# A change to a kernel

A Trainium2 kernel in raw Bass. Each change is traced through the code before it is run; then its result is given, and at the end why.

## The inputs

From the reference program:

~~~python
D_MODEL = 1024
BATCH = 1
SEQ = 256
DEPTH = 2
N_META = 16
EPS = 1e-6
SSD_D_INNER = 2 * D_MODEL
SSD_HEAD_DIM = 64
SSD_HEADS = SSD_D_INNER // SSD_HEAD_DIM
SSD_GROUPS = 8
SSD_HPG = SSD_HEADS // SSD_GROUPS
SSD_STATE = 128
SSD_CONV = 4
SSD_CHUNK = 128
SSD_CONV_DIM = SSD_D_INNER + 2 * SSD_GROUPS * SSD_STATE
SSD_IN_DIM = SSD_D_INNER + SSD_CONV_DIM + SSD_HEADS
MLA_HEADS = 16
MLA_NOPE = 64
MLA_ROPE = 32
MLA_V = 64
MLA_QK = MLA_NOPE + MLA_ROPE
MLA_Q_RANK = 384
MLA_KV_RANK = 256
MLA_IN_DIM = MLA_Q_RANK + MLA_KV_RANK + MLA_ROPE
ROPE_THETA = 10000.0
ATTN_BLOCK = 128
D_FF = 4 * D_MODEL
N_SSD_LAYERS = (DEPTH + 1) // 2
N_MLA_LAYERS = DEPTH // 2
N_MEM = 256
RMS_EPS = 1e-6
N_SUBNORMS = 6
ML_HEADS = 4
ML_QK_DIM = D_MODEL // 2 // ML_HEADS
ML_V_DIM = D_MODEL // ML_HEADS
ML_CHUNK = 64
ML_GATE_CAP = 15.0
ML_IN_WIDTH = 2 * ML_HEADS * ML_QK_DIM + 2 * D_MODEL + 2 * ML_HEADS
SB_HEADS = 16
SB_HEAD_DIM = D_MODEL // SB_HEADS
SB_BLOCK = 128
XA_HEADS = 4
def setup_inputs(seed=0):
    out = dict(first_inputs(seed))
    for name, value in second_inputs(seed + 1).items():
        if name != "x":
            out[name + "_2"] = value
    return out
def setup_inputs(seed=0):
    import zlib
    import numpy as np
    out = dict(_drawn_inputs(seed))
    spreads = {}
    factors = {'ssd_norm': 2.672,
     'mla_q_a_norm': 8.0,
     'mla_kv_a_norm': 8.0,
     'mla_q_norm': 8.0,
     'mla_k_norm': 8.0,
     'mem_norm_gain_2': 28.159,
     'ml_head_gain_2': 51.136,
     'norm_gains_2': 4.818}
    for name, (base, spread) in spreads.items():
        noise = np.random.default_rng([zlib.crc32(name.encode()), seed]).standard_normal(out[name].shape)
        drawn = base * np.exp(spread * noise) if base else spread * noise
        out[name] = __import__('jax').numpy.asarray(drawn.astype(out[name].dtype))
    for name, factor in factors.items():
        out[name] = (out[name] * factor).astype(out[name].dtype)
    return out
~~~

## The kernel

This version passes the check below. Parts that the changes do not touch are left out, as marked.

~~~python
from contextlib import ExitStack
import concourse.bass as bass
from concourse import mybir
ALU = mybir.AluOpType
ACT = mybir.ActivationFunctionType
AX = mybir.AxisListType
F32 = mybir.dt.float32
F32R = mybir.dt.float32r
T1 = 272
T2 = 256
NMETA = 16
TILES = [(0, 16), (16, 128), (144, 128)]
LATENT = (3, 4, 5, 0, 1, 2)
QUART = [(0, 6), (6, 6), (12, 5), (17, 5)]
LOGS = "natural_log_exp_and_others"
EXPS = "exp_and_others"
COLS = {}
_at = 0
# ... lines 19 to 25 stand in the diff
    COLS[_n] = (_at, _w)
    _at += _w
NCOL = _at
NFIRST = COLS["ntge"][0]
KC = {
    "dt": 8, "ssd": 8, "ssdo": 8, "up0": 8, "down0": 8, "up1": 8, "down1": 8,
    "mlain": 8, "wqb": 3, "wk": 2, "wv": 8, "mlao": 8,
    "gate": 8, "mlin": 8, "mlo": 8, "sbqkv": 8, "sbo": 8,
    "xq0": 8, "xkv0": 8, "xo0": 8, "xq1": 8, "xkv1": 8, "xo1": 8, "gu0": 8, "gu1": 8,
# ... lines 35 to 73 left out
NORMS = {"mix0": ("lnmix", 0, 0, T1), "mlp0": ("lnmlp", 0, 0, T1), "mla": ("lnmix", 1, 0, T1),
         "mlp1": ("lnmlp", 1, NMETA, T2), "ml": ("ng", 0, NMETA, T2), "xa0": ("ng", 2, NMETA, T2),
         "ffn0": ("ng", 4, NMETA, T2), "sb": ("ng", 6, NMETA, T2), "xa1": ("ng", 8, NMETA, T2),
# ... lines 77 to 91 left out
    def then_inc(self, sem, n):
        return self
class Queue:
    def __init__(self, eng):
        self.eng, self.seen, self.i, self.fed, self.tab, self.root = eng, {}, 0, 0, "", None
    def wait_ge(self, sem, n):
        if self.eng is None:
            return
        assert n >= 1, sem.name
        if self.seen.get(sem.name, 0) < n:
            self.seen[sem.name] = n
            self.eng.wait_ge(sem, n)
# ... lines 104 to 108 left out
    def matmul(self, o, l, r, start, stop, skip=False):
        return self.eng.matmul(o, l, r, start=start, stop=stop, skip_group_check=skip) if self.eng else Nothing()
    def transpose(self, o, i, ident):
        return self.eng.transpose(o, i, ident) if self.eng else Nothing()
    def activation(self, o, i, f, scale=1.0, bias=0.0, accum=None):
        if self.eng is None:
            return Nothing()
        if accum is None:
            return self.eng.activation(o, i, f, bias=bias, scale=scale)
        return self.eng.activation(o, i, f, bias=bias, scale=scale, accum_out=accum)
# ... lines 119 to 143 left out
    def mset(self, o, v):
        return self.eng.memset(o, v) if self.eng else Nothing()
    def dma(self, o, i):
        return self.eng.dma_start(o, i) if self.eng else Nothing()
def bc(ap, n):
    return ap.unsqueeze(1).broadcast_to([ap.shape[0], n, ap.shape[1]])
def bl(ap, n):
    return ap.unsqueeze(2).broadcast_to([ap.shape[0], ap.shape[1], n])
def build_program(nc, cpack, xin, memin, W, out):
    with ExitStack() as ctx:
        def sb(name, shape, dt=F32):
            return ctx.enter_context(nc.sbuf_tensor(name, shape, dt))
# ... lines 156 to 158 left out
        def sig(name):
            sigs.append(Sig(sem(name)))
            return sigs[-1]
        cp = sb("cp", [128, NCOL])
        def cc(name, i=0, w=None, p0=0, p1=128):
            a, full = COLS[name]
            return cp[p0:p1, a + i:a + i + (full - i if w is None else w)]
        X = sb("X", [128, 8, T1])
        HNH = sb("HNH", [128, 8, T1], F32R)
        HNL = sb("HNL", [128, 8, T1], F32R)
        ASH = sb("ASH", [128, 16, T1], F32R)
        ASL = sb("ASL", [128, 16, T1], F32R)
        RAW = sb("RAW", [128, NRAW, 1024])
        WH = sb("WH", [128, NWS, 1024], F32R)
        WL = sb("WL", [128, NWS, 1024], F32R)
        SCR = sb("SCR", [128, 16128])
        Rbuf = sb("Rbuf", [128, 6, T1])
        SQ = sb("SQ", [128, 8, T1])
        TMP = sb("TMP", [128, 8, T1])
        MX2 = sb("MX2", [128, 16])
        RM = sb("RM", [128, T2])
        banks = [ctx.enter_context(nc.psum_tensor(f"pb{i}", [128, 512], F32)) for i in range(8)]
        SUMS = banks[7]
# ... lines 182 to 184 left out
        at = [0]
# ... lines 186 to 210 left out
        def act_split(q, i):
            while q.fed < min(i + LEAD + 1, len(PLAN)):
# ... lines 213 to 218 left out
                q.activation(WH[:, j % NWS, 0:n], RAW[:, j % NRAW, 0:n], ACT.Copy).then_inc(*hi(j))
# ... lines 220 to 294 left out
        def pe_product(q, key, k, T, free):
# ... lines 296 to 305 left out
            t = q.matmul(SUMS[:, 0:T], cc("ones"), SQ[:, slot, 0:T], k == 0, k == last)
# ... lines 307 to 318 left out
        def pool_pair(q, key, c, T):
            if c % 2 and c < 6:
                q.wait_ge(*square[key, c])
                q.tt(SQ[:, c - 1, 0:T], SQ[:, c - 1, 0:T], SQ[:, c, 0:T], ALU.add).then_inc(*pair(key, c // 2))
        def act_square(q, key, c, a, T, ready):
            q.wait_ge(*ready)
            q.activation(SQ[:, c, 0:T], a, ACT.Square).then_inc(*square(key, c))
        def act_table(q, key, r, T, D, free=None, eps=None):
# ... lines 327 to 330 left out
            q.activation(r, SUMS[0:r.shape[0], 0:T], ACT.Ln, 1.0 / D,
# ... lines 332 to 345 left out
        def act_norm(q, key, c, ready, free, d=None):
# ... lines 347 to 351 left out
            q.activation(HNH[:, c, 0:T] if d is None else d, x, ACT.Copy, cc(gname, gi * 8 + c, 1)).then_inc(*high(key, c))
# ... lines 353 to 359 left out
        def act_part(q, tag, c, dst, src, free, *ready, scale=1.0):
# ... lines 361 to 364 left out
            q.activation(dst, src, ACT.Copy, scale).then_inc(*ah(tag, c))
# ... lines 366 to 377 left out
        aex = carve(1)
        cbm = carve(2, 128)
        xdt = carve(2, 256)
        xdd = carve(2, 256)
        btk = carve(2, 128)
        EE = carve(2, 512)
        CE = carve(512)
        STA = carve(2, 256)
# ... lines 386 to 391 stand in the diff
        dtp = sig("dt_pe")
        ident, tap, tanh, silu = sig("conv_base"), sig("conv_tap"), sig("tanh"), sig("silu")
        prep_b, prep_a = sig("prep_b"), sig("prep_a")
        cbd, xdtd, xddd, btkd = sig("cb_masked"), sig("xdt"), sig("xdd"), sig("bt")
        cex, cem = sig("c_decay"), sig("c_scaled")
        rel, dexp, weighed = sig("decay_relu"), sig("decay_exp"), sig("weighed")
        yps, sps = sig("y_ps"), sig("state_ps")
        sta0, stv, sta1 = sig("state0"), sig("state1_decayed"), sig("state1")
# ... lines 400 to 419 left out
        def pe_dt_core(q, k):
            b = banks[3]
            if k == 0:
                q.wait_ge(*dtd["adt"])
                for i, (o, L) in enumerate(TILES):
                    q.transpose(b[0:L, 64 * i:64 * i + 32], dtT[0:32, 0, o:o + L], cc("ident", 0, 32, 0, 32))
                    t = q.transpose(b[0:L, 64 * i + 32:64 * i + 64], dtT[0:32, 5, o:o + L], cc("ident", 0, 32, 0, 32))
# ... lines 427 to 433 left out
        def pe_prepare(q, g, i):
# ... lines 435 to 445 left out
            q.transpose(b[0:L, 128:256], G[:, 0, o:o + L], cc("ident"))
            t = q.transpose(b[0:L, 256:384], G[:, 1, o:o + L], cc("ident"))
            if i < 2:
                t = q.transpose(b[0:L, 384:512], G[:, 2, o:o + L], cc("ident"))
# ... lines 450 to 453 left out
            for h in range(4):
                t = q.matmul(a[:, 128 * h:128 * h + L], DSEL[:, 4 * g + h:4 * g + h + 1].broadcast_to([64, 128]),
                             ACS[:, o:o + L], True, True)
            t.then_inc(*prep_a(g, i))
        def pe_apply(q, g, i):
            o, L, z = ssd_tile(g, i)
            yb, sbk = banks[5], banks[6]
# ... lines 461 to 471 left out
                t = q.matmul(o_, xdt[0:L, z, 64 * h:64 * h + 64], E4[0:L, h, 0:L], True, i == 0)
                if i:
                    t = q.matmul(o_, STA[:, i - 1, 64 * h:64 * h + 64], CE[:, 128 * h:128 * h + 128], False, True)
            t.then_inc(*yps(g, i))
            if i < 2:
                if i:
                    q.wait_ge(*sta0[g])
                elif g:
# ... lines 480 to 486 stand in the diff
                q.wait_ge(*square[key, c])
                t = q.matmul(SUMS[:, 0:T], cc("ones"), SQ[:, 2 * s + c, 0:T], c == 0, c == 1)
            t.then_inc(*summed(key))
        def pe_ssd_core(q, g, k):
            if k == 1:
                pe_prepare(q, g, 0)
            elif k == 2:
                pe_prepare(q, g, 1)
# ... lines 495 to 554 left out
        def act_dt_core(q, k):
            b = banks[3]
            q.wait_ge(*dtp[k])
            if k == 0:
                for i, (o, L) in enumerate(TILES):
                    q.activation(adk[0:L, i, :], b[0:L, 64 * i + 32:64 * i + 64], ACT.Copy)
                    t = q.activation(dtk[0:L, i, :], b[0:L, 64 * i:64 * i + 32], ACT.Copy)
                t.then_inc(*dta("tok"))
                q.activation(DSEL[:, :], cc("dsel", 0, 32, 0, 64), ACT.Copy).then_inc(*aca("selectors"))
                q.wait_ge(*acd["scanned", 2])
                q.activation(ACS[0:32, :], dtT[0:32, 3, :], ACT.Copy).then_inc(*aca("high"))
            else:
                for i, (o, L) in enumerate(TILES):
                    q.activation(acs[0:L, i, :], b[0:L, 64 * i:64 * i + 32], ACT.Copy).then_inc(*dta("acs", i))
                q.activation(dec[:, :], b[:, 96:128], ACT.Exp).then_inc(*dta("dec"))
                for i in range(2):
                    L = TILES[i][1]
                    q.wait_ge(*dtd["to_end", i])
                    q.activation(dte[0:L, i, :], dte[0:L, i, :], ACT.Exp).then_inc(*dta("dte", i))
        def act_prepare(q, g, i):
            o, L, z = ssd_tile(g, i)
            b, a = banks[3], banks[4]
            E4 = EE[:, z, :].rearrange("p (h l) -> p h l", h=4)
            A4 = a[:, :].rearrange("p (h l) -> p h l", h=4)
            if i < 2:
# ... lines 580 to 585 stand in the diff
                p = (g, 1) if i == 2 else (g - 1, 2)
                if p[0] >= 0:
                    q.wait_ge(*yps[p])
                q.activation(CE[:, :], a[:, :], ACT.Exp).then_inc(*cex(g, i))
            p = before(g, i, 2)
            if p is not None:
                q.wait_ge(*yps[p])
            for h in range(4):
                t = q.activation(E4[0:L, h, 0:L], A4[0:L, h, 0:L], ACT.Relu, -1.0, acs[0:L, i, 4 * g + h:4 * g + h + 1])
# ... lines 595 to 597 left out
        def act_ssd_core(q, g, k):
# ... lines 599 to 604 left out
            elif k == 3:
                q.wait_ge(*sps[g, 0])
# ... lines 607 to 609 left out
                q.activation(STA[:, 0, :], banks[6][:, 0:256], ACT.Copy).then_inc(*sta0(g))
            elif k == 5:
                act_prepare(q, g, 2)
            elif k == 9:
                for c in range(2):
                    q.wait_ge(*gated[g])
                    q.activation(SQ[:, 2 * s + c, 0:T1], YB[:, s, c, :], ACT.Square).then_inc(*square(key, c))
# ... lines 617 to 633 left out
        def act_normed(q, c):
            q.wait_ge(*xn[c])
            q.activation(HNH[:, c, 0:T1], SQ[:, c, 0:T1], ACT.Copy, cc("lnmix", c, 1)).then_inc(*nh(c))
        def act_ssd(q):
# ... lines 638 to 645 left out
            for n in range(48):
                act_block(q, "ssd", 0, n, T1)
                if n % 6 < 4:
# ... lines 649 to 653 left out
                    q.activation(TMP[:, n % 3, 0:T1], ssd_source(n), ACT.Identity, cc("convw", 96 + ch, 1),
                                 cc("convb", ch, 1)).then_inc(*ident(n))
# ... lines 656 to 710 left out
        def dve_prepare(q, g, i):
# ... lines 712 to 718 left out
            xd = xdt[0:L, z, :].rearrange("p (h d) -> p h d", h=4)
            if p is not None:
                q.wait_ge(*yps[p])
                if p[1] < 2:
                    q.wait_ge(*xddd[p])
            q.tt(xd, b[0:L, 128:384].rearrange("p (h d) -> p h d", h=4), bl(dtk[0:L, i, 4 * g:4 * g + 4], 64),
                 ALU.mult).then_inc(*xdtd(g, i))
            if i < 2:
                q.wait_ge(*xdtd[g, i])
# ... lines 728 to 733 stand in the diff
            o, L, z = ssd_tile(g, i)
            E4 = EE[:, z, :].rearrange("p (h l) -> p h l", h=4)
            q.wait_ge(*dexp[g, i])
            q.wait_ge(*cbd[g, i])
            q.tt(E4[0:L, :, 0:L], E4[0:L, :, 0:L], bc(cbm[0:L, z, 0:L], 4), ALU.mult).then_inc(*weighed(g, i))
        def dve_take(q, g, i):
            o, L, z = ssd_tile(g, i)
            G, y = G6[:, g % 3], YB[:, g % 2]
            if i == 1:
# ... lines 743 to 749 left out
                q.wait_ge(*sps[g, 1])
# ... lines 751 to 759 left out
        def dve_ssd_core(q, g, k):
# ... lines 761 to 781 left out
            elif k == 12:
                dve_newton(q, key, row(RG0 + s, T1), SUMS[:, 0:T1], 256, rough[key])
# ... lines 784 to 799 left out
        def dve_taps(q, n):
            if n % 6 < 4:
                q.wait_ge(*ident[n])
# ... lines 803 to 808 left out
        def dve_normed(q, c):
            q.wait_ge(*rms["mix0"])
            q.wait_ge(*summed["mix0"])
            q.tt(SQ[:, c, 0:T1], X[:, c, 0:T1], row(RST, T1), ALU.mult).then_inc(*xn(c))
        def dve_normed_low(q, c):
            q.wait_ge(*nh[c])
            q.stt(HNL[:, c, 0:T1], SQ[:, c, 0:T1], cc("lnmix", c, 1), HNH[:, c, 0:T1].bitcast(F32), ALU.mult,
# ... lines 816 to 822 left out
        def dve_ssd(q):
# ... lines 824 to 826 left out
            dve_newton(q, "mix0", row(RST, T1), SUMS[:, 0:T1], 1024, rough["mix0"])
# ... lines 828 to 858 left out
            for n in range(56, 61):
                for g, k in ssd_cores(n):
                    dve_ssd_core(q, g, k)
            for m in range(8):
                dve_x(q, "ssdo", 1, m, evd[AT["ssdo", 0, m]])
                if m:
                    dve_norm(q, "mlp0", m - 1)
        def pool_ssd(q):
# ... lines 867 to 872 stand in the diff
                        i = 1 if k == 2 else 2
                        o, L = TILES[i]
                        C4 = CE[:, :].rearrange("p (h l) -> p h l", h=4)
                        q.wait_ge(*cex[g, i])
                        q.tt(C4, C4, bc(G6[:, g % 3, 3, o:o + L], 4), ALU.mult).then_inc(*cem(g, i))
            for m in range(8):
                pool_pair(q, "mlp0", m, T1)
        r2 = sig("r_squared")
# ... lines 881 to 924 left out
        def dve_mlp(q, l, nxt):
            key, T = f"mlp{l}", MT[l]
            for kind, q4 in mlp_order():
                for m in range(8):
                    if kind == "up":
# ... lines 930 to 933 left out
                        if n == 0:
                            r = row(RST, T)
                            dve_newton(q, key, r, SUMS[:, 0:T], 1024, rough[key])
# ... lines 937 to 970 left out
        at[0] = 0
        ql = carve(5, T1)
        kpr = carve(2, T1)
        Kt = carve(16, T1)
        vtk = carve(2, 1024)
        vmt = carve(8, 128)
        Qt = carve(2, 512)
        RC = carve(8)
        RK = carve(2, T1)
        PP = carve(2, 832)
        PT1 = carve(2, 512)
# ... lines 982 to 989 stand in the diff
        IDR = sb("IDR", [128, 128], F32R)
        CMR = sb("CMR", [128, 128], F32R)
        QSQ = SQ[:, 0:4, :].rearrange("p a b -> p (a b)")[:, 0:1024].rearrange("p (a b) -> p a b", b=512)
        SC = 96 ** -0.5
        maskr = sig("mask_rounded")
        rc, rcs = sig("latent_rms"), sig("latent_sums")
# ... lines 996 to 1001 stand in the diff
        csum, qss, lnq, rq, rh = sig("q_sums"), sig("q_ss"), sig("q_ln"), sig("q_rough"), sig("q_root")
        bk, kw = sig("k_root_ps"), sig("k_weighed")
        score, mxd, mbd, ex = sig("scores"), sig("row_max"), sig("max_scaled"), sig("p_exp")
        rsd, nrm = sig("sum_recip"), sig("p_normed")
        tp1, tp2, pt1, pt2 = sig("p_tps"), sig("p_tps_rest"), sig("p_copied"), sig("p_copied_rest")
        pv = sig("pv_ps")
        QTILES = (16, 144)
        SEGS = ((272, 144), (0, 272))
# ... lines 1010 to 1013 left out
        def pe_kv_roots(q):
            q.wait_ge(*rms["mla"])
            for c in range(2):
                q.wait_ge(*square["kv", c])
                t = q.matmul(SUMS[:, 0:T1], cc("ones"), SQ[:, 3 + c, 0:T1], c == 0, c == 1)
# ... lines 1019 to 1021 left out
            for n in range(3):
                for c in range(2):
                    a = SQ[:, 3 + c, QTILES[n - 1]:QTILES[n - 1] + 128] if n else SQM[:, c, :]
                    t = q.matmul(banks[5][:, 2 + n:3 + n], a, cc("i256"), c == 0, c == 1)
            t.then_inc(*rcs("kv"))
        def pe_q_roots(q):
            q.wait_ge(*rms["col", "kv"])
            for n in range(2):
                for j in range(3):
                    q.wait_ge(*square["q", j])
                    t = q.matmul(banks[5][:, n:n + 1], SQ[:, 5 + j, QTILES[n]:QTILES[n] + 128], cc("i384"), j == 0, j == 2)
            t.then_inc(*rcs("q"))
        def pe_ksum(q, c):
# ... lines 1035 to 1041 stand in the diff
            for k in range(2):
                q.wait_ge(*al["meta", k])
                q.wait_ge(*lo[(i0, i1)[k]])
            for v in range(6):
                n, f = divmod(v, 2)
                o = banks[VBANK[v]][0:128 if n else 32, :]
                if v > 2:
                    q.wait_ge(*vev[v - 3])
                elif v == 2:
# ... lines 1051 to 1093 left out
                    t = q.matmul(banks[3][:, 500 + c:501 + c],
                                 QSQ[0:96, p % 2, 256 * e + 128 * n:256 * e + 128 * n + 128], cc("ones", 0, 1, 0, 96),
                                 True, True)
                if p and e == 0:
                    pe_key_root(q, 2 * p)
            t.then_inc(*csum(p))
        def pe_key_root(q, h):
            if h:
                q.wait_ge(*kw[h - 1])
# ... lines 1103 to 1109 stand in the diff
            q.wait_ge(*qd[p])
            q.wait_ge(*qss[p])
            q.wait_ge(*kw[h])
            if p:
                q.wait_ge(*ex[h - 2])
            else:
                q.wait_ge(*vev[3])
            for n, (c0, w) in enumerate(SEGS):
                o = 256 * e + 128 * n
# ... lines 1119 to 1127 left out
        def pe_transposed(q, p):
# ... lines 1129 to 1134 left out
            for e in range(2):
                for n in range(2):
                    c = p_columns(e, n, 0)
                    t = q.transpose(banks[5][:, 256 * e + 128 * n:256 * e + 128 * n + 128], P[:, c:c + 128], cc("ident"))
            t.then_inc(*tp1(p))
        def pe_transposed_rest(q, p):
# ... lines 1141 to 1143 left out
            for e in range(2):
                c = p_columns(e, 1, 128)
                q.transpose(banks[6][:, 128 * e:128 * e + 128], P[:, c:c + 128], cc("ident"))
            for n in range(2):
                c = p_columns(1, n, -32)
                t = q.transpose(banks[6][0:32, 256 + 128 * n:384 + 128 * n], P[:, c:c + 32], cc("ident"))
            t.then_inc(*tp2(p))
        def pe_outputs(q, p):
            o = banks[7]
            if p:
                q.wait_ge(*al["o", p - 1])
            else:
                q.wait_ge(*rkd["sums"])
# ... lines 1157 to 1163 stand in the diff
                         False, True)
            for e in range(2):
                vc = 128 * p + 64 * e
                t = q.matmul(o[64 * e:64 * e + 64, 128:256], vtk[:, 1, vc:vc + 64], PT2[:, p % 2, 128 * e:128 * e + 128],
                             False, True, True)
            t.then_inc(*pv(p))
        def pe_mla(q):
            xs = hn_chunks("mla")
            for n, j in enumerate(LATENT):
# ... lines 1173 to 1231 left out
        def act_lat(q, j):
            act_part(q, "lat", j, ASH[:, j, 0:T1], ql[:, j, :], use[AT["down0", 2, 7]], evd[AT["mlain", 0, j]],
                     scale=cc("qan", j, 1) if j < 3 else cc("kvan", j - 3, 1))
            if j > 2:
                m = ql[:, j, 0:16].unsqueeze(1).broadcast_to([128, 2, 16])
                act_part(q, "meta", j - 3, LMH[:, j - 3, :].rearrange("p (a b) -> p a b", b=16), m, None,
                         scale=cc("kvan", j - 3, 1))
                q.activation(SQM[:, j - 3, :].rearrange("p (a b) -> p a b", b=16),
                             ql[:, j, 0:16].unsqueeze(1).broadcast_to([128, 8, 16]), ACT.Square)
            key, c, s = ("q", j, 5 + j) if j < 3 else ("kv", j - 3, j)
            q.activation(SQ[:, s, 0:T1], ql[:, j, :], ACT.Square).then_inc(*square(key, c))
# ... lines 1243 to 1263 left out
                                 M[:, 8 + c:9 + c])
            a.then_inc(*ex(2 * p + e))
        def act_transposed(q, p):
            q.wait_ge(*tp1[p])
            if p > 1:
                q.wait_ge(*pv[p - 2])
            q.activation(PT1[:, p % 2, :], banks[5][:, :], ACT.Copy).then_inc(*pt1(p))
        def act_transposed_rest(q, p):
            q.wait_ge(*tp2[p])
# ... lines 1273 to 1278 stand in the diff
            q.wait_ge(*qss[p])
            q.activation(r[:, 4:8], r[:, 0:4], ACT.Ln, 1.0 / 96, cc("eps")).then_inc(*lnq(p))
            q.wait_ge(*lnq[p])
            q.activation(r[:, 4:8], r[:, 4:8], ACT.Exp, -0.5).then_inc(*rq(p))
        def act_out(q, p):
            act_part(q, "o", p, ASH[:, 8 + p, 0:T2], banks[7][:, 0:256], use[AT["down0", 3, 7]], pv[p])
        def act_mla(q):
# ... lines 1286 to 1292 stand in the diff
                    act_table(q, "mla", row(RST, T1), T1, 1024, r2[0])
                if j < 5:
                    act_lat(q, j)
                else:
                    q.wait_ge(*evd[AT["mlain", 0, 5]])
                    q.activation(kpr[64:96, 1, :], kpr[64:96, 0, :], ACT.Square).then_inc(*ksq(0))
                if n == 3:
                    act_table(q, "kv", row(RKV, T1), T1, 256)
                    act_columns(q, "kv", 2, 3)
            for c in range(8):
# ... lines 1303 to 1306 left out
                q.activation(Kt[0:64, 2 * c + 1, :], b[64:128, :], ACT.Copy)
                if c > 2:
                    q.wait_ge(*ksp[c - 3])
                q.activation(SQ[:, c % 3, 0:T1], b, ACT.Square).then_inc(*eva(i))
# ... lines 1311 to 1320 left out
            q.activation(RKP[0:16, :], RK[0:16, 1, :], ACT.Copy).then_inc(*rka("high"))
# ... lines 1322 to 1351 left out
        def dve_low_lat(q, j):
# ... lines 1353 to 1355 left out
            if j > 2:
                q.wait_ge(*ah["meta", j - 3])
                q.stt(LML[:, j - 3, :].rearrange("p (a b) -> p a b", b=16),
                      ql[:, j, 0:16].unsqueeze(1).broadcast_to([128, 2, 16]), cc("kvan", j - 3, 1),
                      LMH[:, j - 3, :].bitcast(F32).rearrange("p (a b) -> p a b", b=16), ALU.mult,
                      ALU.subtract).then_inc(*al("meta", j - 3))
        def dve_rope_keys(q, k):
            v = TMP[64:96, 0, 0:T1]
            w = TMP[64:128, 1, 0:T1]
            if k == 0:
                q.wait_ge(*rms["kv"])
                q.stt(w, SUMS[64:128, 0:T1], 256 * 1e-6, row(RKV, T1)[64:128, :], ALU.add, ALU.mult).then_inc(*kpe("inverse"))
# ... lines 1368 to 1380 left out
                q.wait_ge(*kpe["twice"])
                q.wait_ge(*kpe["inverse"])
                q.stt(kpr[64:128, 1, :], kpr[64:128, 1, :], 1.0 / 256, w, ALU.mult, ALU.mult).then_inc(*kpe("scaled"))
        def dve_columns(q, key, c0, n):
            dve_newton(q, ("col", key), RC[:, c0:c0 + n], banks[5][:, c0:c0 + n], 1, rough["col", key])
        def dve_value(q, v):
            n, f = divmod(v, 2)
            b = banks[VBANK[v]]
# ... lines 1389 to 1394 stand in the diff
                q.ts(vtk[:, n - 1, 512 * f:512 * f + 512], b[:, :], RC[:, 2 + n:3 + n], ALU.mult).then_inc(*vev(v))
        def dve_query(q, p):
            q.wait_ge(*use[AT["wqb", 0, 2 * p + 1]])
            if p > 1:
                q.wait_ge(*score[2 * p - 3])
            q.stt(Qt[:, p % 2, :].rearrange("p (e t) -> p e t", e=2),
                  banks[p % 2][:, :].rearrange("p (e t) -> p e t", e=2), cc("qn"), bc(cc("cs", NMETA, T2), 2),
                  ALU.mult, ALU.mult).then_inc(*qd(p))
        def dve_weigh_key(q, h):
            q.wait_ge(*kfill[h // 2])
            q.wait_ge(*bk[h])
# ... lines 1406 to 1439 left out
        def dve_mla(q):
            dve_norm(q, "mla", 7)
            R = row(RST, T1)
            for n, j in enumerate(LATENT):
                i, b = dve_block(q, "mlain", 0, j, T1)
                if n == 0:
                    dve_newton(q, "mla", R, SUMS[:, 0:T1], 1024, rough["mla"])
                    q.wait_ge(*rms["mla"])
                if n == 4:
                    dve_newton(q, "kv", row(RKV, T1), SUMS[:, 0:T1], 256, rough["kv"])
# ... lines 1450 to 1476 left out
            q.tt(RK[0:16, 1, :], RK[0:16, 1, :], SUMS[0:16, 0:T1], ALU.mult).then_inc(*rkd("sums"))
# ... lines 1478 to 1487 left out
            q.tt(RKP[32:48, :], RK[0:16, 1, :], RKP[0:16, :].bitcast(F32), ALU.subtract).then_inc(*rkd("low"))
# ... lines 1489 to 1518 left out
            dve_out(q, 7)
            for m in range(8):
                i, b = dve_block(q, "mlao", 0, m, T2)
                q.wait_ge(*use[i])
                q.wait_ge(*xadd[0, 3, m])
                q.tt(X[:, m, NMETA:T1], X[:, m, NMETA:T1], b, ALU.add).then_inc(*evd(i))
                if m == 0:
                    dve_split(q, i + 2)
                else:
# ... lines 1528 to 1533 stand in the diff
                q.copy(Kt[64:128, 2 * p:2 * p + 2, :], bc(kpr[64:128, 1, :], 2)).then_inc(*kfill(p))
            q.wait_ge(*kfill[7])
            for p in range(8):
                P = PP[:, p % 2, :]
                r = MX[:, p % 2, 12:16].rearrange("p (e n) -> p n e", n=2)
                q.wait_ge(*rsd[p])
                for n, (c0, w) in enumerate(SEGS):
                    d = P[:, 288 * n:288 * n + 2 * w].rearrange("p (e k) -> p e k", e=2)
# ... lines 1542 to 1545 left out
        at[0] = 0
# ... lines 1547 to 1555 left out
        NEXT = {"mlo": "xa0", "xo0": "ffn0", "fd0": "sb", "sbo": "xa1", "xo1": "ffn1", "fd1": None}
        GAIN = {"mlo": 1, "xo0": 3, "fd0": 5, "sbo": 7, "xo1": 9, "fd1": 11}
        HNFREE = {"xa0": ("mlin", 0, 23), "ffn0": ("xq0", 0, 7), "sb": ("gu0", 0, 43), "xa1": ("sbqkv", 0, 23),
                  "ffn1": ("xq1", 0, 7)}
        LAST = {"ml": ("down1", 3, 7), "xa0": ("mlin", 0, 23), "ffn0": ("xq0", 0, 7), "sb": ("fd0_5", 1, 7),
# ... lines 1561 to 1618 left out
        def act_fill_end(q, kind, l, m):
            if kind == "k":
# ... lines 1621 to 1624 left out
                q.activation(KM[:, m, :], bank_of(i)[:, 0:T2], ACT.Copy).then_inc(*eva(i))
# ... lines 1626 to 1630 left out
            for t in range(2):
                q.activation(VM[:, t, 256 * m:256 * m + 256], bank_of(i + t)[:, 0:256], ACT.Copy).then_inc(*eva(i + t))
# ... lines 1633 to 1668 left out
        def pe_warm(q, n):
            for i in range(n):
                q.matmul(banks[4][:, 0:256], cc("ones"), cc("m384", 0, 256), True, True)
# ... lines 1672 to 1714 left out
        def dve_post_norm(q, post):
# ... lines 1716 to 1719 left out
            dve_newton(q, post, r, SUMS[:, 0:T2], 1024, rough[post])
# ... lines 1721 to 1757 left out
            dve_part(q, tag, c, ASL[:, c0 + c, 0:T2], MR[:, c, :], ASH[:, c0 + c, 0:T2])
        at[0] = base
        gt = carve(6, T2)
        KQ = carve(2, 2, T2)
        vtk2 = carve(2, 2, 256)
        RT = carve(2)
        wkt = carve(2, 4)
        E3 = carve(2, 384)
        EBm = carve(2, T2)
# ... lines 1767 to 1772 stand in the diff
        de, ee, em, eb, dm = sig("log_d"), sig("d_exp"), sig("d_masked"), sig("floor_exp"), sig("d_scored")
        ab, mxn, dsq, hg, hgo = sig("den_abs"), sig("den_max"), sig("den_squared"), sig("h_normed"), sig("h_gated")
        def ml_cores(n):
            return [(h, n - 6 * h - 6) for h in range(4) if n - 6 * h - 6 in (0, 2, 3, 4, 5)]
        def pe_gate_core(q, k):
            if k == 1:
                q.wait_ge(*rms["ml"])
                for t in range(2):
                    mm = q.transpose(banks[4][:, 128 * t:128 * t + 128], row(RST, T2)[:, 128 * t:128 * t + 128], cc("ident"))
                mm.then_inc(*rtp("ml"))
            elif k == 4:
                q.wait_ge(*gd["w"])
                q.transpose(banks[3][:, 0:4], gt[0:4, 2, 0:128], cc("ident", 0, 4, 0, 4))
                q.transpose(banks[3][:, 4:8], gt[0:4, 2, 128:256], cc("ident", 0, 4, 0, 4)).then_inc(*gp("w"))
        def pe_ml_core(q, h, k):
# ... lines 1788 to 1802 stand in the diff
                    q.wait_ge(*rtc["ml"])
                q.matmul(banks[4][:, 0:256], key[:, 0:128], qry, True, True)
                q.matmul(banks[4][:, 256:384], key[:, 128:256], qry[:, 128:256], True, True).then_inc(*scr(h))
            elif k == 2:
                bn, bd = banks[5], banks[6]
                q.wait_ge(*dm[h])
                q.wait_ge(*eva[AT["mlin", 0, 6 * h + 3]])
                if h:
                    q.wait_ge(*hg[h - 1])
# ... lines 1812 to 1821 left out
            elif k == 3:
                key = "ml", h
                q.wait_ge(*(rms["ml", h - 1] if h else rms["mem"]))
                for c in range(2):
                    q.wait_ge(*square[key, c])
                    q.matmul(SUMS[:, 0:T2], cc("ones"), SQ[:, 2 * s + c, 0:T2], c == 0, False)
                q.wait_ge(*dsq[h])
                q.matmul(SUMS[:, 0:T2], cc("ones"), SQ[:, 4 + s, 0:T2], False, True).then_inc(*summed(key))
# ... lines 1830 to 1855 left out
        def act_gate_core(q, k):
            if k == 0:
                q.table(EXPS)
                q.wait_ge(*gd["biased"])
                q.activation(gt[0:64, 0, :], gt[0:64, 0, :], ACT.Tanh, 1.0 / 15).then_inc(*ga("tanh"))
            elif k == 1:
                q.wait_ge(*gd["f"])
                q.activation(gt[0:4, 2, :], gt[0:4, 1, :], ACT.Abs).then_inc(*ga("abs"))
                q.wait_ge(*ga["abs"])
                q.activation(gt[0:4, 2, :], gt[0:4, 2, :], ACT.Exp, -1.0).then_inc(*ga("exp"))
                q.wait_ge(*ga["exp"])
                q.activation(gt[0:4, 2, :], gt[0:4, 2, :], ACT.Ln, 1.0, cc("one", 0, 1, 0, 4)).then_inc(*ga("ln"))
        def act_ml_core(q, h, k):
# ... lines 1869 to 1876 left out
            elif k == 2:
# ... lines 1878 to 1882 left out
                for c in range(2):
                    q.activation(SQ[:, 2 * s + c, 0:T2], banks[5][:, 256 * c:256 * c + 256],
# ... lines 1885 to 1889 left out
        def act_mlstm(q):
            act_block(q, "gate", 0, 0, T2)
            act_table(q, "ml", row(RST, T2), T2, 1024, r2[1])
            for n in range(24):
# ... lines 1894 to 1901 left out
                if j == 3:
# ... lines 1903 to 1907 left out
                    for t in range(2):
                        q.activation(vtk2[:, h % 2, t, :], bank_of(i - 1 + t)[:, 0:256], ACT.Copy,
# ... lines 1910 to 1926 left out
        def dve_gate_core(q, k):
            g = [gt[0:4, i, :] for i in range(6)]
            one = cc("onerow", 0, 256, 0, 4)
            if k == 0:
                q.wait_ge(*evd[AT["gate", 0, 0]])
                q.ts(gt[0:64, 0, :], gt[0:64, 0, :], cc("gatb", 0, 1, 0, 64), ALU.add).then_inc(*gd("biased"))
            elif k == 1:
# ... lines 1934 to 1936 left out
                q.ts(gt[0:64, 0, :], gt[0:64, 0, :], 15.0, ALU.mult).then_inc(*gd("capped"))
                q.wait_ge(*gd["capped"])
                q.copy(g[1], gt[32:36, 0, :]).then_inc(*gd("f"))
            elif k == 2:
                q.wait_ge(*ga["ln"])
                q.stt(g[1], g[1], 0.0, g[2], ALU.min, ALU.subtract).then_inc(*gd("log_f"))
                q.wait_ge(*gd["log_f"])
                q.scan(g[3], one, g[1], 0.0, ALU.mult, ALU.add).then_inc(*gd("b"))
# ... lines 1945 to 1950 stand in the diff
            elif k == 4:
                q.wait_ge(*gp["w"])
                q.copy(wkt[:, :, :], banks[3][:, 0:8].rearrange("p (i h) -> p i h", i=2)).then_inc(*gd("wk"))
        def dve_ml_core(q, h, k):
            s = h % 2
            E = E3[:, s, :]
            H = HH[:, s]
            dn = TMP[:, 4, 0:T2]
            if k == 0:
                q.wait_ge(*bb_[h])
# ... lines 1961 to 1969 left out
            elif k == 2:
# ... lines 1971 to 1974 left out
                q.stt(SQ[:, 4 + s, 0:T2], dn, 2e-6, dn, ALU.mult, ALU.mult).then_inc(*dsq(h))
            elif k == 4:
                r = row(RG0 + s, T2)
                dve_newton(q, ("ml", h), r, SUMS[:, 0:T2], 256, rough["ml", h], 0.0)
# ... lines 1979 to 1987 left out
        def dve_mlstm(q):
# ... lines 1989 to 1991 left out
            dve_newton(q, "ml", R, SUMS[:, 0:T2], 1024, rough["ml"])
            q.wait_ge(*rms["ml"])
            q.wait_ge(*use[i])
            q.tt(gt[0:64, 0, :], b[0:64, :], R[0:64, :], ALU.mult).then_inc(*evd(i))
            for n in range(24):
# ... lines 1997 to 2015 left out
                if n == 8:
                    dve_newton(q, "mem", RM[:, :], SUMS[:, 0:T2], 1024, rough["mem"])
# ... lines 2018 to 2029 left out
        def pool_mlstm(q):
            def core(n):
                for h, k in ml_cores(n):
                    s = h % 2
                    E = E3[:, s, :]
                    if k == 0:
                        q.wait_ge(*ee[h])
                        q.tt(E, E, cc("m384"), ALU.mult).then_inc(*em(h))
                    elif k == 4:
# ... lines 2039 to 2044 stand in the diff
                    pool_pair(q, "mem", n, T2)
            for m in range(6):
                core(24 + m)
            pool_post(q, "mlo")
            pool_post_norm(q, "mlo")
        at[0] = base
        QX = carve(2, 2, T2)
        SX = carve(2, 2, T2)
        PX = carve(2, 2, T2)
# ... lines 2054 to 2060 left out
        def pe_xa_core(q, l, h, k):
# ... lines 2062 to 2073 left out
            elif k == 1:
# ... lines 2075 to 2077 left out
                for j in range(2):
                    for i in range(2):
                        t = q.transpose(banks[5][:, 256 * j + 128 * i:256 * j + 128 * i + 128],
                                        SX[:, s, i, 128 * j:128 * j + 128], cc("ident"))
# ... lines 2082 to 2122 left out
        def act_xa_core(q, l, h, k):
# ... lines 2124 to 2132 left out
            elif k == 1:
# ... lines 2134 to 2136 left out
                q.activation(PX[:, s].rearrange("p j q -> p (j q)"), banks[5][:, :], ACT.Copy).then_inc(*xp(l, h))
# ... lines 2138 to 2174 left out
        def dve_cross(q, l):
# ... lines 2176 to 2178 left out
            for m in range(8):
                i, b = dve_block(q, f"xq{l}", 0, m, T2)
                if m == 0:
                    if l:
                        dve_split(q, i + 1)
                    dve_newton(q, key, R, SUMS[:, 0:T2], 1024, rough[key])
# ... lines 2185 to 2267 left out
        def dve_ffn(q, l):
# ... lines 2269 to 2273 left out
            for kind, q4 in ffn_order():
                c0, n = QUART[q4]
                if kind == "up":
                    for j in range(n):
# ... lines 2278 to 2280 left out
                        if x == 0:
                            dve_newton(q, key, R, SUMS[:, 0:T2], 1024, rough[key])
# ... lines 2283 to 2328 left out
        at[0] = base
# ... lines 2330 to 2340 left out
        def pe_sb_core(q, c, k):
            s = c % 2
            if k == 0:
# ... lines 2344 to 2346 left out
                for i in range(2):
                    t = q.transpose(banks[5][:, 128 * i:128 * i + 128], vT3[:, s, 128 * i:128 * i + 128], cc("ident"))
# ... lines 2349 to 2365 left out
            else:
                if c:
                    q.wait_ge(*al["sb", c - 1])
# ... lines 2369 to 2376 left out
        def pe_sb(q):
            xs = hn_chunks("sb")
            for n in range(24):
                pe_block(q, "sbqkv", 0, n, T2, xs)
                if n == 0:
                    pe_rest(q, "sb", T2)
# ... lines 2383 to 2389 left out
            pe_post(q, "sbo", as_chunks("sb", 0, 8, T2), rms["sb"])
            pe_post_norm(q, "sbo")
        def act_sb_core(q, c, k):
# ... lines 2393 to 2409 left out
            else:
                act_part(q, "sb", c, ASH[:, c, 0:T2], banks[6][:, 0:T2], use[AT["fd0_5", 0, 7]], sbo[c, 1])
        def act_sb(q):
            q.table(LOGS)
            for n in range(24):
                act_block(q, "sbqkv", 0, n, T2)
                if n == 0:
                    act_table(q, "sb", row(RST, T2), T2, 1024, evd[AT[LAST["sb"]]])
# ... lines 2418 to 2428 left out
        def dve_sb_core(q, c, k):
# ... lines 2430 to 2439 left out
            elif k == 2:
                for e in range(2):
# ... lines 2442 to 2444 left out
                    q.tt(Ws[:, s, e, :], banks[3 + e][:, 0:384], cc("n384"), ALU.add).then_inc(*zd(c, e))
            else:
                dve_part(q, "sb", c, ASL[:, c, 0:T2], banks[6][:, 0:T2], ASH[:, c, 0:T2])
        def dve_sb(q):
            R = row(RST, T2)
            dve_norm(q, "sb", 7)
            for n in range(24):
# ... lines 2452 to 2454 left out
                if n == 0:
                    dve_newton(q, "sb", R, SUMS[:, 0:T2], 1024, rough["sb"])
                    q.wait_ge(*rms["sb"])
# ... lines 2458 to 2477 left out
        def pool_sb(q):
            for n in range(28):
                for c, k in sb_cores(n):
                    if k == 0:
                        for e in range(2):
                            L = Ls[:, c % 2, e, :]
                            q.wait_ge(*lsp[c, e])
                            q.tt(L, L, cc("s384"), ALU.mult).then_inc(*lm(c, e))
# ... lines 2486 to 2570 left out
def kernel(**inputs):
# ... lines 2572 to 2579 left out
    def padded(w, m, at=0):
        o = np.zeros((w.shape[0], m), np.float32)
# ... lines 2582 to 2598 left out
    arr["mlain"] = lay(np.concatenate([wm[:, 0:640], np.zeros((1024, 64), np.float32), kp, kp[:, 16:32],
# ... lines 2600 to 2607 left out
    gw = np.zeros((1024, 128), np.float32)
# ... lines 2609 to 2634 left out
    C = np.zeros((128, NCOL), np.float32)
# ... lines 2636 to 2641 left out
    put("eps", np.full((128, 1), 1e-6, np.float32))
    put("one", np.ones((128, 1), np.float32))
    put("ident", np.eye(128, dtype=np.float32))
    le = (j[:, None] <= j[None, :]).astype(np.float32)
    lt = (j[:, None] < j[None, :]).astype(np.float32)
    put("tri", le)
    put("ntge", -(j[:, None] >= j[None, :]).astype(np.float32))
    put("nones", -np.ones((128, 128), np.float32))
    put("ones", np.ones((128, 128), np.float32))
    one = np.ones((128, 128), np.float32)
    put("m384", np.concatenate([le, one, le], 1))
    put("s384", np.concatenate([lt, one, lt], 1))
# ... lines 2654 to 2660 stand in the diff
    bdm = np.zeros((128, 128), np.float32)
# ... lines 2662 to 2668 stand in the diff
    put("i384", np.full((128, 1), 1.0 / 384, np.float32))
    put("i256", np.full((128, 1), 1.0 / 256, np.float32))
    inv = (1.0 / (np.float32(10000.0) ** (np.arange(0, 32, 2, dtype=np.float32) / np.float32(32)))).astype(np.float32)
    ang = (np.arange(T1, dtype=np.float32)[:, None] * inv[None, :]).astype(np.float32)
    put("cs", np.concatenate([np.ones((64, T1), np.float32), np.cos(ang).T, np.cos(ang).T, -np.sin(ang).T,
                              np.sin(ang).T], 0))
    put("onerow", np.ones((128, 256), np.float32))
    for l in range(2):
        put("lnmix", colm(f["ln_mix"][l]), 8 * l)
# ... lines 2678 to 2684 left out
    put("dsel", np.concatenate([np.eye(32, dtype=np.float32)] * 2, 0))
    put("alog", f["ssd_a_log"][0][:, None])
    d = f["ssd_d"][0].reshape(16, 2)
    put("ssdd", np.broadcast_to(d[:, 0][None, :], (64, 16)), 0, 0)
    put("ssdd", np.broadcast_to(d[:, 1][None, :], (64, 16)), 0, 64)
# ... lines 2690 to 2695 left out
    put("kn1", np.concatenate([f["mla_k_norm"][0][0:64], np.ones(64, np.float32)])[:, None])
# ... lines 2697 to 2708 left out
    ap = {n: nc.dram_tensor(n, list(a.shape), mybir.dt.float32, kind="ExternalInput").ap() for n, a in arrays.items()}
    out = nc.dram_tensor("out_0", [128, 8, T2], mybir.dt.float32, kind="ExternalOutput").ap()
# ... lines 2711 to 2715 left out
~~~

## The check

Each version is built for the chip and then run in the instruction-level simulator with its race detector on. The run must end, and the outputs must be finite and agree with the reference within bounds. A version can fail by a data race, a semaphore race, a deadlock, NaN or inf, wrong values, a read of memory that it has not written, or a refusal by the build. The simulator fills memory that was never written with NaN and refuses most reads of bytes that still belong to an earlier tile.

## Change 1, to the kernel above

~~~diff
--- before.py
+++ after.py
@@ -19,7 +19,7 @@
 for _n, _w in [("eps", 1), ("one", 1), ("lnmix", 16), ("ones", 128), ("ident", 128), ("tri", 128), ("convw", 128),
                ("convb", 32), ("dtb", 1), ("dsel", 32), ("alog", 1), ("ssdd", 16), ("ssdn", 16), ("lnmlp", 16),
                ("ntge", 128), ("nones", 128),
-               ("m384", 384), ("s384", 384), ("n384", 384), ("cmask", 128), ("sel2", 30), ("bdm", 128),
+               ("m384", 384), ("s384", 384), ("n384", 384), ("cmask", 128), ("sel2", 142), ("bdm", 128),
                ("i384", 1), ("i256", 1), ("rsel", 16), ("cs", 272), ("onerow", 256),
                ("qan", 3), ("kvan", 2), ("qn", 1), ("kn", 1), ("kn1", 1), ("memn", 8), ("ng", 96), ("gatb", 1),
                ("hg", 8)]:
@@ -386,6 +386,7 @@
         ACS = sb("ACS", [64, T1], F32R)
         DSEL = sb("DSEL", [64, 32], F32R)
         halved = sig("conv_halved")
+        spare = sig("spare_state_rows")
         xn, nh, nl = sig("x_normed"), sig("xn_high"), sig("xn_low")
         acd, aca = sig("decay_rows_dve"), sig("decay_rows_act")
         dtd, dta = sig("dt_dve"), sig("dt_act")
@@ -480,7 +481,7 @@
                     q.wait_ge(*sta1[g - 1])
                 q.wait_ge(*btkd[g, i])
                 q.wait_ge(*xddd[g, i])
-                q.matmul(sbk[:, 0:256], btk[0:L, i, :], xdd[0:L, i, :], True, True).then_inc(*sps(g, i))
+                q.matmul(sbk[:, 0:256], btk[:, i, :], xdd[:, i, :], True, True).then_inc(*sps(g, i))
         def pe_group_sums(q, key, s, T, free):
             q.wait_ge(*free)
             for c in range(2):
@@ -580,6 +581,8 @@
                 q.wait_ge(*xdtd[g, i])
                 if g:
                     q.wait_ge(*sps[g - 1, i])
+                else:
+                    q.wait_ge(*spare["btk"])
                 q.activation(btk[0:L, i, :], b[0:L, 384:512], ACT.Copy).then_inc(*btkd(g, i))
             q.wait_ge(*prep_a[g, i])
             if i:
@@ -728,6 +731,8 @@
                 q.wait_ge(*dta["dte", i])
                 if g:
                     q.wait_ge(*sps[g - 1, i])
+                else:
+                    q.wait_ge(*spare["xdd"])
                 q.tt(xdd[0:L, i, :].rearrange("p (h d) -> p h d", h=4), xd, bl(dte[0:L, i, 4 * g:4 * g + 4], 64),
                      ALU.mult).then_inc(*xddd(g, i))
         def dve_weigh(q, g, i):
@@ -867,6 +872,8 @@
             q.wait_ge(s_cp[0], 16)
             q.ts(cc("convw"), cc("convw"), 0.5, ALU.mult).then_inc(*halved("w"))
             q.ts(cc("convb"), cc("convb"), 0.5, ALU.mult).then_inc(*halved("b"))
+            q.mset(btk[:, 0, :], 0.0).then_inc(*spare("btk"))
+            q.mset(xdd[:, 0, :], 0.0).then_inc(*spare("xdd"))
             for n in range(61):
                 for g, k in ssd_cores(n):
                     if k in (2, 5):
@@ -982,8 +989,8 @@
         PT2 = carve(2, 512)
         MX = carve(2, 16)
         RH = carve(2, 12)
-        RKP = sb("RKP", [48, T1], F32R)
-        RSEL = sb("RSEL", [48, 16], F32R)
+        RKP = sb("RKP", [128, T1], F32R)
+        RSEL = sb("RSEL", [128, 16], F32R)
         LMH = sb("LMH", [128, 2, 32], F32R)
         LML = sb("LML", [128, 2, 32], F32R)
         SQM = sb("SQM", [128, 2, 128])
@@ -996,6 +1003,7 @@
         kpe, kfill = sig("k_rope"), sig("k_rope_filled")
         ksq = sig("k_rope_squared")
         ksp = sig("k_summed")
+        cleared = sig("spare_rows_cleared")
         rkz, rkd, rka = sig("k_root_cleared"), sig("k_root_dve"), sig("k_root_act")
         vps, vev = sig("v_ps"), sig("v_evicted")
         qd, qsq = sig("q_roped"), sig("q_squared")
@@ -1035,7 +1043,7 @@
             if c == 0:
                 q.wait_ge(*kpe["inverse"])
             q.wait_ge(*eva[AT["wk", 0, c]])
-            t = q.matmul(SUMS[0:16, 0:T1], cc("sel2", 14 - 2 * c, 16), SQ[:, c % 3, 0:T1], c == 0, c == 7)
+            t = q.matmul(SUMS[:, 0:T1], cc("sel2", 14 - 2 * c, 128), SQ[:, c % 3, 0:T1], c == 0, c == 7)
             t.then_inc(*ksp(c))
         def pe_values(q):
             i0, i1 = q.block("wv", 0, 0), q.block("wv", 0, 1)
@@ -1103,7 +1111,7 @@
             else:
                 q.wait_ge(*eva[AT["wk", 0, 7]])
                 q.wait_ge(*rkd["low"])
-            q.matmul(banks[2][:, 0:T1], RSEL[:, h:h + 1].broadcast_to([48, 128]), RKP[:, :], True, True).then_inc(*bk(h))
+            q.matmul(banks[2][:, 0:T1], RSEL[:, h:h + 1].broadcast_to([128, 128]), RKP[:, :], True, True).then_inc(*bk(h))
         def pe_scores(q, p, e):
             h = 2 * p + e
             b = banks[3 + e]
@@ -1157,7 +1165,7 @@
             q.wait_ge(*pt1[p])
             q.wait_ge(*pt2[p])
             q.wait_ge(*vev[5])
-            q.matmul(o[:, 0:256], vmt[0:32, p, :], PT2[0:32, p % 2, 256:512], True, False, True)
+            q.matmul(o[:, 0:256], vmt[:, p, :], PT2[:, p % 2, 256:512], True, False, True)
             for e in range(2):
                 vc = 128 * p + 64 * e
                 q.matmul(o[64 * e:64 * e + 64, 0:256], vtk[:, 0, vc:vc + 64], PT1[:, p % 2, 256 * e:256 * e + 256], False,
@@ -1273,6 +1281,7 @@
             if p > 1:
                 q.wait_ge(*pv[p - 2])
             q.activation(PT2[:, p % 2, 0:256], banks[6][:, 0:256], ACT.Copy)
+            q.wait_ge(*cleared["PT2"])
             q.activation(PT2[0:32, p % 2, 256:512], banks[6][0:32, 256:512], ACT.Copy).then_inc(*pt2(p))
         def act_root(q, p):
             r = RH[:, p % 2, :]
@@ -1286,7 +1295,7 @@
             q.table(LOGS)
             q.activation(IDR[:, :], cc("ident"), ACT.Copy).then_inc(*maskr("ident"))
             q.activation(CMR[:, :], cc("cmask"), ACT.Copy).then_inc(*maskr("mask"))
-            q.activation(RSEL[:, :], cc("rsel", 0, 16, 0, 48), ACT.Copy).then_inc(*maskr("selectors"))
+            q.activation(RSEL[:, :], cc("rsel"), ACT.Copy).then_inc(*maskr("selectors"))
             for n, j in enumerate(LATENT):
                 act_block(q, "mlain", 0, j, T1)
                 if n == 0:
@@ -1389,6 +1398,7 @@
             q.wait_ge(*(vps[v] if v < 5 else use[AT["wv", 0, 1]]))
             q.wait_ge(*rms["col", "kv"])
             if n == 0:
+                q.wait_ge(*cleared["vmt"])
                 q.stt(vmt[0:32, 4 * f:4 * f + 4, :], b[0:32, :].rearrange("p (a b) -> p a b", b=128), RC[0:32, 2:3],
                       bc(cc("bdm", 0, 128, 0, 32), 4), ALU.mult, ALU.mult).then_inc(*vev(v))
             else:
@@ -1528,6 +1538,9 @@
                     dve_norm(q, "mlp1", m - 1)
         def pool_mla(q):
             q.mset(RKP[:, :].bitcast(F32), 0.0).then_inc(*rkz(0))
+            q.mset(vmt, 0.0).then_inc(*cleared("vmt"))
+            q.mset(PT2[:, :, 256:512], 0.0).then_inc(*cleared("PT2"))
+            q.wait_ge(*cleared["PT2"])
             q.wait_ge(*kpe["scaled"])
             q.wait_ge(*evd[AT["wk", 0, 7]])
             for p in range(8):
@@ -1767,6 +1780,7 @@
         SO = carve(2, 2, T2)
         HH = carve(2, 2, T2)
         ga, gd, gp = sig("gate_act"), sig("gate_dve"), sig("gate_pe")
+        gzero = sig("gate_rows_cleared")
         mtanh, so = sig("o_tanh"), sig("o_gate")
         rtp, rtc = sig("ml_root_turned"), sig("ml_root_on_rows")
         bb_, scr, num, den = sig("b_ps"), sig("ml_scores"), sig("num_ps"), sig("den_ps")
@@ -1788,15 +1802,15 @@
             s = h % 2
             E = E3[:, s, :]
             if k == 0:
-                sel = cc("ident", h, 1, 0, 4).broadcast_to([4, 128])
+                sel = cc("ident", h, 1).broadcast_to([128, 128])
                 q.wait_ge(*gd["bm"])
                 if h:
                     q.wait_ge(*eb[h - 1])
                     q.wait_ge(*dm[h - 1])
                 else:
                     q.wait_ge(*gd["wk"])
-                q.matmul(banks[3][:, 0:256], sel, gt[0:4, 4, :], True, True)
-                q.matmul(banks[3][:, 256:512], sel, gt[0:4, 5, :], True, True).then_inc(*bb_(h))
+                q.matmul(banks[3][:, 0:256], sel, gt[:, 4, :], True, True)
+                q.matmul(banks[3][:, 256:512], sel, gt[:, 5, :], True, True).then_inc(*bb_(h))
                 key, qry = KQ[:, s, 0, :], KQ[:, s, 1, :]
                 q.wait_ge(*evd[AT["mlin", 0, 6 * h + 1]])
                 if not h:
@@ -1945,6 +1959,7 @@
                 q.wait_ge(*gd["b"])
                 q.tt(g[2], g[0], g[3], ALU.subtract).then_inc(*gd("w"))
                 q.wait_ge(*gd["w"])
+                q.wait_ge(*gzero[0])
                 q.scan(g[4], one, g[2], 0.0, ALU.mult, ALU.max).then_inc(*gd("m"))
                 q.wait_ge(*gd["m"])
                 q.tt(g[5], g[3], g[4], ALU.add).then_inc(*gd("bm"))
@@ -2039,6 +2054,7 @@
                         q.wait_ge(*hg[h])
                         q.wait_ge(*so[h, 5])
                         q.tt(HH[:, s], HH[:, s], SO[:, s], ALU.mult).then_inc(*hgo(h))
+            q.mset(gt[:, 4:6, :], 0.0).then_inc(*gzero(0))
             for n in range(24):
                 core(n)
                 if n < 8:
@@ -2654,7 +2670,7 @@
     neg = np.where(lt > 0, 0.0, -1e30).astype(np.float32)
     put("n384", np.concatenate([neg, 0 * one, neg], 1))
     put("cmask", np.where(j[None, :] <= j[:, None], 0.0, -1e30).astype(np.float32))
-    sel = np.zeros((128, 30), np.float32)
+    sel = np.zeros((128, 142), np.float32)
     sel[0:64, 14] = 1.0
     sel[64:128, 15] = 1.0
     put("sel2", sel)
@@ -2662,7 +2678,7 @@
     bdm[0:16, 0:64] = 1.0
     bdm[16:32, 64:128] = 1.0
     put("bdm", bdm)
-    rsel = np.zeros((48, 16), np.float32)
+    rsel = np.zeros((128, 16), np.float32)
     rsel[0:16] = np.eye(16)
     rsel[32:48] = np.eye(16)
     put("rsel", rsel)
~~~

### Trace

1. Hunks in order.
 - `sel2` width 30→142 in `COLS`.
 - New `spare` signal.
 - State matmul reads `btk[:, i, :]`, `xdd[:, i, :]` into banks[6].
 - ACT and DVE wait on `spare` at g=0. Pool clears slot 0 of `btk` and `xdd`.
 - `RKP`, `RSEL` 48→128 rows. New `cleared` signal.
 - `pe_ksum` writes `SUMS[:, 0:T1]` (bank 7), 128 rows.
 - The key-root matmul into banks[2] contracts over 128 rows.
 - The meta-value matmul reads all rows of `vmt` and `PT2[..., 256:512]`.
 - ACT waits `cleared["PT2"]`, `RSEL` is copied on 128 rows, and DVE waits `cleared["vmt"]`. Pool clears both.
 - `gzero` signal: gate matmuls use all rows of `gt[:, 4]` and `gt[:, 5]`, a DVE wait, a Pool clear.
 - Host: `sel` [128,142], `rsel` [128,16].

2. Is `sel2` in bounds, and are the sums the same? The slice starts at 14-2c with 128 columns. c=0 takes 14..141, c=3 takes 8..135, c=7 takes 0..127; the width is 142. The ones sit in columns 14 and 15, so they land in output rows 2c and 2c+1, as before. All other rows add 0. `sel = np.zeros((128, 142)...)` matches the declared width. `sel2` comes after `ntge`, so `NFIRST` does not move. The growth is 448 bytes a partition; NRAW and NWS are not printed, so no total can be formed.

3. Who else uses SUMS rows 16..127 when `pe_ksum` starts? The kv statistic sits there on all rows. Its late reader is `q.stt(w, SUMS[64:128, 0:T1], ... ).then_inc(*kpe("inverse"))`, after `rms["kv"]`. For c==0 the PE does `q.wait_ge(*kpe["inverse"])`, and `dve_newton` for "kv" stands earlier on DVE. The first matmul has start set. The Trainium skill's PSUM page says this clears written-bits for the bank on the quadrants written, which now means all four. An open group on rows 32..127 of bank 7 would suffer. The printed groups there (kv sums, c==1 stop) are closed. A later user, `pe_outputs`, waits `rkd["sums"]`, the read of SUMS[0:16]. Rows 16..127 of these sums have no printed reader. `SQ[:, c % 3]` was already read on all 128 rows.

4. State matmul. TILES[0] has L=16 and TILES[1] has L=128; i=2 makes no state. Slot 1 is written in full by `btk[0:L, i, :]` and by `xdd[0:L, i, :]`. In slot 0 rows 0..15 are written and rows 16..127 come from `q.mset(btk[:, 0, :], 0.0)` and `q.mset(xdd[:, 0, :], 0.0)`. Both factors are zero there, so neither NaN nor a stale value enters.

5. Could a clear land after the data? For g=0, i=0 ACT waits `spare["btk"]` (value 1) and DVE waits `spare["xdd"]` (value 2). Both increments come from Pool, in that order. ACT's wait for 1 could only be met by the btk clear, if Pool completes in order. Each Q7 core works through its share in order and an instruction completes when all eight are done, so the second cannot finish first. For g=1..7 slot 0 rows 0..15 are rewritten after `sps[g - 1, 0]`; the zero rows are never touched again. The PE waits `btkd` and `xddd`, which carry the order from the clears. At kernel start these SCR bytes have no earlier user in the printed lines.

6. Deadlock in the SSD part? The two clears wait only on what the two `convw`/`convb` scalings wait on, `s_cp`. They stand before the Pool loop whose first wait is `cex`. No cycle.

7. `RKP`: `q.mset(RKP[:, :].bitcast(F32), 0.0)` covers whatever RKP's height is, now 128 rows. ACT fills 0..15, DVE 32..47; rows 16..31 and 48..127 stay zero. `RSEL` is copied by `cc("rsel")` over 128 partitions; C starts as zeros and rsel is a full [128,16]. The matmul's operands are [128,128] by broadcast and [128,272], both F32R, K equal to 128 on each. It waits `rkd["low"]` at h=0, as before; the rkz ordering is in left-out lines, yet the printed mset is the same instruction, and the high and low writes already had to follow it. The new rows are written by nothing but that mset.

8. `vmt` and `PT2` live in SCR. Offsets in floats: ql 0..1360, kpr to 1904, Kt to 6256, vtk to 8304, vmt 8304..9328, Qt to 10352, RC to 10360, RK to 10904, PP to 12568, PT1 to 13592, PT2 13592..14616. Does the Pool clear overrun a live SSD tile? Before `pool_mla`, `pool_ssd` ends with `pool_pair(q, "mlp0", m, T1)`, which waits `square["mlp0", c]` for c=1,3,5. Those squares follow `dve_x` of ssdo chunks, issued after every DVE SSD core and after `use` of ssdo matmuls. The PE completes matmuls in program order, so all SSD reads are over; ACT is a strict FIFO. Pool is therefore behind SSD. Whether the MLP carves SCR lies in lines 881 to 924, left out. The printed MLP users touch SUMS, RST rows and ASH.

9. Is each clear before the data in the MLA part? DVE writes `vmt[0:32, ...]` for v=0,1 after `cleared["vmt"]` (1); ACT writes `PT2[0:32, p % 2, 256:512]` after `cleared["PT2"]` (2). The unguarded copy before it writes `PT2[:, p % 2, 0:256]`, columns the mset `PT2[:, :, 256:512]` leaves alone. The PE waits `pt2[p]` and `vev[5]`; vev 0 and 1 precede 5 on DVE. For p=0,1,7 rows 32..127 are 0·0 in both slots, because no printed write reaches them. The `True, False, True` flags and output shape are unchanged, so the accumulation opens as before.

10. Pool's self wait on `cleared["PT2"]` follows its own increment, so it is met. The clears wait for nothing inside MLA, so no cycle with the DVE or ACT waits.

11. Gate rows. `sel = cc("ident", h, 1).broadcast_to([128, 128])` has 1 only in row h, h=0..3. It selects row h of `gt[:, 4]`; rows 4..127 multiply by 0, but must be finite. `q.mset(gt[:, 4:6, :], 0.0)` writes them. Is any write of slots 4 and 5 ahead of it? The first is `q.scan(g[4], ...)`, directly after `q.wait_ge(*gzero[0])`; `g[5]` is written later on DVE. Tanh and the bias work only touch slot 0; slots 1..3 are separate. The PE waits `gd["bm"]`, which is after both.

12. Could the gate clear race with MLA's use of the same SCR bytes? `gt` starts at `base`, whose value is left out, and may overlay Kt. Pool's last printed MLA wait is `rsd[p]`; the end of `pool_mla` is in lines 1542 to 1545, left out, and so is Pool's MLP share. `pool_pair` exists for the norm keys and would wait for mlp1 squares, which follow mlao matmuls and so all MLA reads. That closure rests partly on unseen lines and stays the open point. After the mLSTM, `SX` overlays slots 4 and 5, written only after later PE products; the wider PE read is earlier on the PE.

13. Legality: every mset is fp32 to SBUF from Pool, with starts at partition 0. No PSUM operand goes to Pool. Three more semaphores are taken; the total is not printed.

14. Weighing: every widened contraction has zeros written on both sides or a zero selector over zeroed rows, and each clear is ordered before the data. The riskiest new access is the early Pool clear in shared SCR, `gt` above all. For `vmt` and `PT2` it is closed by `pool_pair(q, "mlp0", m, T1)`; for `gt` the DVE side closes at `q.wait_ge(*gzero[0])` and the earlier side is only probable. The forecast is a pass, with a data race as the main alternative.

Verdict before the run: it passes the check (chance of passing: 83 in 100).

### Result

The version passed the check. It also gave the right result on a Trainium2 chip.

## Why change 1 passed

A near version failed with a data race:

~~~text
RaceCondition: Serialization hazard (Pool instruction with Q7 core 4 writing SBUF partitions 64-79 then Pool instruction with Q7 core 0 writing SBUF partitions 64-79): the earlier instruction is Pool instruction #98 and engine Pool is only synchronized with Pool instructions through #95 when the current instruction issues; two Q7 cores both reading, or both writing, the same 16 SBUF partitions at the same time can corrupt data and hang the Pool engine (seen on trn2 hardware). Make the Pool engine wait for the earlier instruction's completion before it issues the current one.
Earlier instruction:
[cut]
~~~

From that version to this one:

~~~diff
--- before.py
+++ after.py
@@ -1541,4 +1541,5 @@
             q.mset(vmt, 0.0).then_inc(*cleared("vmt"))
             q.mset(PT2[:, :, 256:512], 0.0).then_inc(*cleared("PT2"))
+            q.wait_ge(*cleared["PT2"])
             q.wait_ge(*kpe["scaled"])
             q.wait_ge(*evd[AT["wk", 0, 7]])
~~~

The place most easily broken is in `pool_mla`. The widened clear of `RKP` and the new clears of `vmt` and `PT2` start at partition 0 and cover 128 rows, so Q7 core 4 writes partitions 64-79. The next Pool compute instruction is `q.copy(Kt[64:128, 2 * p:2 * p + 2, :], ...)`. Its operand starts at partition 64, so core 0 writes partitions 64-79.

The bytes differ, but the message gives the rule: two Q7 cores both writing the same 16 partitions at one time can corrupt data and hang Pool, so Pool must wait for the earlier completion. The GPSIMD page of the Trainium skill adds that consecutive Pool instructions are no barrier between cores.

The added `q.wait_ge(*cleared["PT2"])` gives that order. The near version differs only by lacking it. Its message has core 4, then core 0, on partitions 64-79, with earlier instruction #98 and Pool synchronized only through #95. The likely pair is the `PT2` clear and the first `Kt` copy. The waits on `kpe["scaled"]` and `evd[AT["wk", 0, 7]]` stood there too and did not cover it.

Before the change `RKP` had 48 rows, so its clear used cores 0 to 2 and never touched partitions 64-127. Later, `q.wait_ge(*kfill[7])` stands between the copies at start 64 and the Pool work that follows, the `gt` clear at start 0 included.

The trace in hindsight. The outcome was right, but the line that decides it was not understood. Step 10 asks of the self wait only whether it deadlocks ("it is met"), and step 1 omits that wait from its list. Steps 2, 4, 7, 9 and 11 do close the zero-row and clear-before-data risks.

Step 14 is false in "The riskiest new access is the early Pool clear in shared SCR, `gt` above all": the near run points to the clears at start 0 followed by the `Kt` copy at start 64.

Steps 7, 8 and 12 rested partly on left-out lines; the pass settles in the simulator that the `RKP`, `vmt`, `PT2` and `gt` clears race with nothing. Step 5's signal values 1 and 2 rest on the left-out `Sig` code.

To carry over. When a Pool clear is added or widened to 128 partitions, compare its start partition with those of the Pool compute instructions after it; if different Q7 cores then write the same 16 partitions, Pool must wait for the clear's completion first, even where the bytes are disjoint.
